# A change to a kernel

A Trainium2 kernel in raw Bass. Each change is traced through the code before it is run; then its result is given, and at the end why.

## The inputs

From the reference program:

~~~python
D_MODEL = 2048
BATCH = 1
SEQ = 512
DEPTH = 1
D_MIX = D_MODEL
ATTN_WIDTH = D_MIX // 2
LRU_WIDTH = D_MIX - ATTN_WIDTH
ATTN_HEAD_DIM = 128
ATTN_HEADS = ATTN_WIDTH // ATTN_HEAD_DIM
LRU_BLOCKS = 8
LRU_BLOCK_W = LRU_WIDTH // LRU_BLOCKS
CONV_W = 4
LRU_C = 8.0
Q_BLOCK = 128
NORM_EPS = 1e-6
N_IN = 3 * ATTN_WIDTH + ATTN_HEADS + ATTN_WIDTH + LRU_WIDTH + LRU_WIDTH
SPLITS = (ATTN_WIDTH, 2 * ATTN_WIDTH, 3 * ATTN_WIDTH, 3 * ATTN_WIDTH + ATTN_HEADS,
          4 * ATTN_WIDTH + ATTN_HEADS, 4 * ATTN_WIDTH + ATTN_HEADS + LRU_WIDTH)
kernel_name = "hymba_fox_rglru_parallel_heads"
_drawn_inputs = setup_inputs
def setup_inputs(seed: int = 0) -> dict:
    key = jax.random.key(seed)
    ks = jax.random.split(key, 16)
    f32 = jnp.float32
    x = jax.random.normal(ks[0], (BATCH, SEQ, D_MODEL), f32)
    norm_g = 1.0 + 0.01 * jax.random.normal(ks[1], (DEPTH, D_MODEL), f32)
    w_in = jax.random.normal(ks[2], (DEPTH, D_MODEL, N_IN), f32) * D_MODEL ** -0.5
    b_f = 2.0 + 0.5 * jax.random.normal(ks[3], (DEPTH, ATTN_HEADS), f32)
    conv_w = jax.random.normal(ks[4], (DEPTH, CONV_W, LRU_WIDTH), f32) * CONV_W ** -0.5
    conv_b = 0.01 * jax.random.normal(ks[5], (DEPTH, LRU_WIDTH), f32)
    w_rg = jax.random.normal(ks[6], (DEPTH, LRU_BLOCKS, LRU_BLOCK_W, LRU_BLOCK_W), f32) * LRU_BLOCK_W ** -0.5
    b_rg = 0.01 * jax.random.normal(ks[7], (DEPTH, LRU_WIDTH), f32)
    w_ig = jax.random.normal(ks[8], (DEPTH, LRU_BLOCKS, LRU_BLOCK_W, LRU_BLOCK_W), f32) * LRU_BLOCK_W ** -0.5
    b_ig = 0.01 * jax.random.normal(ks[9], (DEPTH, LRU_WIDTH), f32)
    a0 = jax.random.uniform(ks[10], (DEPTH, LRU_WIDTH), f32, minval=0.9, maxval=0.999)
    lru_lambda = jnp.log(a0) - jnp.log1p(-a0)
    attn_norm_g = 1.0 + 0.01 * jax.random.normal(ks[11], (DEPTH, ATTN_WIDTH), f32)
    lru_norm_g = 1.0 + 0.01 * jax.random.normal(ks[12], (DEPTH, LRU_WIDTH), f32)
    w_out = jax.random.normal(ks[13], (DEPTH, D_MIX, D_MODEL), f32) * D_MIX ** -0.5
    final_norm_g = 1.0 + 0.01 * jax.random.normal(ks[14], (D_MODEL,), f32)
    return {"x": x, "norm_g": norm_g, "w_in": w_in, "b_f": b_f, "conv_w": conv_w,
            "conv_b": conv_b, "w_rg": w_rg, "b_rg": b_rg, "w_ig": w_ig, "b_ig": b_ig,
            "lru_lambda": lru_lambda, "attn_norm_g": attn_norm_g, "lru_norm_g": lru_norm_g,
            "w_out": w_out, "final_norm_g": final_norm_g}
def setup_inputs(seed=0):
    import zlib
    import numpy as np
    out = dict(_drawn_inputs(seed))
    spreads = {}
    factors = {'norm_g': 6.482,
     'conv_b': 16.832,
     'b_rg': 60.085,
     'b_ig': 54.901,
     'attn_norm_g': 64.0,
     'lru_norm_g': 64.0,
     'final_norm_g': 31.045}
    for name, (base, spread) in spreads.items():
        noise = np.random.default_rng([zlib.crc32(name.encode()), seed]).standard_normal(out[name].shape)
        drawn = base * np.exp(spread * noise) if base else spread * noise
        out[name] = __import__('jax').numpy.asarray(drawn.astype(out[name].dtype))
    for name, factor in factors.items():
        out[name] = (out[name] * factor).astype(out[name].dtype)
    return out
~~~

## The kernel

This version passes the check below. Parts that the changes do not touch are left out, as marked.

~~~python
import concourse.bass as bass
from concourse import mybir
from contextlib import ExitStack
F32 = mybir.dt.float32
F32R = mybir.dt.float32r
ALU = mybir.AluOpType
ACT = mybir.ActivationFunctionType
AX_X = mybir.AxisListType.X
ds = bass.ds
P = 128
S = 512
TT = S // P
D = 2048
KC = D // P
W = D // 2
NH = W // P
EPS = 1e-6
SCALE = float(P) ** -0.5
LRU_C = 8.0
MASKED = -3.0e38
COL_Q, COL_K, COL_V = 0, W, 2 * W
COL_ZA = 3 * W + NH
COL_X = 4 * W + NH
COL_ZL = 5 * W + NH
RING = 4
CREDIT = RING
UCOLS = 1024
AHEAD = 3
VF = W + NH
A_GROUPS = 3
A_COLS = VF // A_GROUPS
A_FIRST = COL_V + (A_GROUPS - 1) * A_COLS
A_UNITS = 8
ROUNDS = 4
SLABS = 5
B_COLS = 2 * P
B_UNITS = 4
SLOTS = SLABS * B_UNITS
QUARTERS = 4
C_COLS = D // QUARTERS
C_UNITS = 8
N_A = A_GROUPS * A_UNITS
N_B = ROUNDS * SLOTS
N_C = QUARTERS * C_UNITS
B0 = N_A
C0 = N_A + N_B
TRI = [0, 128, 384, 768]
TRI_COLS = 1280
PT_AT = [0, 512, 1024, 896]
ATANH = [1.0 / 15, 1.0 / 13, 1.0 / 11, 1.0 / 9, 1.0 / 7, 1.0 / 5, 1.0 / 3]
V_CONVB, V_BR, V_BI, V_LAM, V_GA, V_GL, V_CONVW = range(7)
N_VEC = 10
def hybrid_layer(nc, x, norm_g, w_in, b_f, conv_w, conv_b, w_rg, b_rg, w_ig, b_ig, lru_lambda,
# ... lines 54 to 58 left out
    with ExitStack() as ctx:
        here = [-(-nc.sbuf_base // 32) * 32]
        def region(nbytes):
            at = here[0]
            here[0] += nbytes
            assert here[0] <= nc.sbuf_usable_end, here[0]
            return at
        def sb(name, shape, at, dt=F32):
            return nc.alloc_sbuf_tensor_at(name, shape, dt, offset=at, align_bytes=4)
        def own(name, shape, dt=F32):
            n = 4
            for s in shape[1:]:
                n *= s
            return sb(name, shape, region(n), dt)
        def sem(name):
            return ctx.enter_context(nc.semaphore(name))
# ... lines 75 to 83 left out
        at_v = region(4 * TT * VF)
        v_raw = sb("v_raw", [P, TT, VF], at_v)
        gain_out = sb("gain_out", [P, D], at_v)
        at_kq = region(8 * 4 * S)
# ... lines 88 to 95 left out
        gain_in = sb("gain_in", [P, D], at_kq)
        at_probs = region(2 * 4 * TRI_COLS)
        probs = sb("probs", [P, 2, TRI_COLS], at_probs)
        junk = sb("junk", [P, D], at_probs)
        at_pT = region(8 * TRI_COLS)
        pT_hi = sb("pT_hi", [P, TRI_COLS], at_pT, F32R)
        pT_lo = sb("pT_lo", [P, TRI_COLS], at_pT + 4 * TRI_COLS, F32R)
        first_hi = sb("first_hi", [P, 2, S], at_pT, F32R)
        first_lo = sb("first_lo", [P, 2, S], at_pT + 4 * TRI_COLS, F32R)
        vh_hi = own("vh_hi", [P, TT, P], F32R)
        vh_lo = own("vh_lo", [P, TT, P], F32R)
        gate_w = own("gate_w", [P, 4, P])
        neg_c = own("neg_c", [NH, S])
        at_neg_c = region(8 * S)
        neg_c_head = sb("neg_c_head", [P, 2, S], at_neg_c)
        gate_hi = sb("gate_hi", [P, 4, P], at_neg_c, F32R)
        gate_lo = sb("gate_lo", [P, 4, P], at_neg_c + 16 * P, F32R)
        neg_c_dram = nc.dram_tensor("neg_c_dram", (NH, S), F32, kind="Internal").ap()
        squares = own("squares", [P, 2, S])
        sum_sq = own("sum_sq", [P, 2, S])
        at_z = region(8 * S)
        z_sig = sb("z_sig", [P, 2, S], at_z)
        u_hi = sb("u_hi", [P, 2, S], at_kq + 12288, F32R)
        u_lo = sb("u_lo", [P, 2, S], at_z, F32R)
        ident = own("ident", [P, P])
        param = own("param", [P, N_VEC * NH])
        param_row = sb("param_row", [N_VEC * NH, P], at_probs + 4 * D)
        neg_ident = own("neg_ident", [NH, NH])
        ones_row = sb("ones_row", [1, P], at_v)
        gain_row = sb("gain_row", [1, D], at_v + 4 * P)
        ms_x0 = own("ms_x0", [P, 1])
        ones_col = own("ones_col", [P, 1])
        bf_all = own("bf_all", [P, NH])
        SPC = TT * NH + NH
        sp_in, sp_e, sp_s, sp_s2, sp_q = (
            sb(name, [P, SPC], at_probs + 4 * D + 4 * P + 4 * SPC * i)
            for i, name in enumerate(("sp_in", "sp_e", "sp_s", "sp_s2", "sp_q")))
        softp = own("softp", [P, SPC])
        s8 = own("s8", [P, NH])
        neg_s8 = own("neg_s8", [P, NH])
        ms_x = own("ms_x", [P, TT])
        rstd_x = own("rstd_x", [P, TT])
        cq = own("cq", [P, 2, TT])
        row_max = own("row_max", [P, 2, TT])
        row_sum = own("row_sum", [P, 2, TT])
        row_inv = own("row_inv", [P, 2, TT])
        rstd_g = own("rstd_g", [P, 2 * TT])
        ms_y = own("ms_y", [P, TT, QUARTERS])
        rstd_y = own("rstd_y", [P, TT])
        bank = ctx.enter_context(nc.psum_tensor("bank", [P, 8, S], F32))
        x_loaded = [sem(f"x_loaded{t}") for t in range(TT)]
        x_half_loaded = sem("x_half_loaded")
        x_half_squared = sem("x_half_squared")
        table_loaded = sem("table_loaded")
        gain_loaded = sem("gain_loaded")
        gain_spread = sem("gain_spread")
        gain_ready = sem("gain_ready")
        params_loaded = sem("params_loaded")
        raw_loaded = [sem(f"raw_loaded{s}") for s in range(RING)]
        gate_w_loaded = sem("gate_w_loaded")
        y_loaded = sem("y_loaded")
        gout_loaded = sem("gout_loaded")
        stored = sem("stored")
        consts_ready = sem("consts_ready")
        ident_zero = sem("ident_zero")
        x_squared = sem("x_squared")
        x_var = sem("x_var")
# ... lines 163 to 178 left out
        kq_hi_ready = sem("kq_hi_ready")
        kq_ready = sem("kq_ready")
        neg_c_ready = sem("neg_c_ready")
        neg_c_stored = sem("neg_c_stored")
        neg_c_loaded = [sem("neg_c_loaded0"), sem("neg_c_loaded1")]
        scores_done = sem("scores_done")
        cq_copied = sem("cq_copied")
        score_read = sem("score_read")
        biased = sem("biased")
        masked = sem("masked")
        row_maxed = sem("row_maxed")
        max_ready = sem("max_ready")
        exp_done = sem("exp_done")
# ... lines 192 to 240 left out
        def wait_alone(engine, semaphore, value):
            engine.wait_ge(semaphore, value).then_inc(waits_passed[engine is nc.sync], 1)
        KIND_A, KIND_B, KIND_C = (2, A_COLS), (KC // B_UNITS, B_COLS), (2, C_COLS)
        def slot(t, s, kind):
            return t[:, s, 0:kind[0] * kind[1]].rearrange("p (k n) -> p k n", k=kind[0])
        block = ctx.enter_context(nc.Block())
        @block.sync
        def _(sp):
            sp.dma_start(x_in[:, 0, 0:D // 2], x_tiles[0][:, 0:D // 2]).then_inc(x_half_loaded, 16)
            sp.dma_start(x_in[:, 0, D // 2:D], x_tiles[0][:, D // 2:D]).then_inc(x_loaded[0], 16)
            def fetch(s, kind, weights, row, col):
                rows = kind[0] * P
                sp.dma_start(slot(raw, s, kind), weights[row:row + rows, ds(col, kind[1])].rearrange(
                    "(k p) n -> p k n", p=P)).then_inc(raw_loaded[s], 16)
            for t in range(1, TT):
                sp.dma_start(x_in[:, t, :], x_tiles[t]).then_inc(x_loaded[t], 16)
                for u in {1: (0, 1), 2: (2, 3), 3: ()}[t]:
                    fetch(u, KIND_A, w_in2, 2 * P * u, A_FIRST)
            for row, src in enumerate((conv_b, b_rg, b_ig, lru_lambda, attn_norm_g, lru_norm_g)):
                sp.dma_start(param_row[row * NH:(row + 1) * NH, :], src[0].rearrange("(n p) -> n p", p=P)
                             ).then_inc(params_loaded, 16)
            sp.dma_start(param_row[V_CONVW * NH:N_VEC * NH, :],
                         conv_w[0].rearrange("k (n p) -> (k n) p", p=P)).then_inc(params_loaded, 16)
            sp.dma_start(bf_all[:], b_f[0].partition_broadcast(P)).then_inc(params_loaded, 16)
            def load(n, s, kind, weights, row, col):
                wait_alone(sp, lo_ready, n + 1)
                fetch(s, kind, weights, row, col)
            for u in range(RING, A_UNITS):
                load(u, u % RING, KIND_A, w_in2, 2 * P * u, A_FIRST)
            with sp.Fori(1, A_GROUPS) as g:
                for u in range(A_UNITS):
                    load(g * A_UNITS + u, u % RING, KIND_A, w_in2, 2 * P * u,
                         A_FIRST - g * A_COLS)
            with sp.Fori(0, ROUNDS) as g:
                for s, col in enumerate((COL_K, COL_Q, COL_X, COL_ZL, COL_ZA)):
                    for u in range(B_UNITS):
                        load(g * SLOTS + (B0 + s * B_UNITS + u), u % RING, KIND_B,
                             w_in2, 4 * P * u, g * B_COLS + col)
                    if s == 1:
                        wait_alone(sp, gates_done, g * 2 + 1)
                        sp.dma_start(gate_w[:, 0:2, :], w_rg[0][ds(g * 2, 2)].rearrange("b c d -> c b d")
                                     ).then_inc(gate_w_loaded, 16)
                        sp.dma_start(gate_w[:, 2:4, :], w_ig[0][ds(g * 2, 2)].rearrange("b c d -> c b d")
                                     ).then_inc(gate_w_loaded, 16)
            with sp.Fori(0, QUARTERS) as q:
                for u in range(C_UNITS):
                    load(q * C_UNITS + (C0 + u), u % RING, KIND_C,
                         w_out2, 2 * P * u, q * C_COLS)
            for t in range(TT):
                for part, cols in enumerate((slice(0, D - C_COLS), slice(D - C_COLS, D))):
                    sp.wait_ge(y_final, 2 * t + part + 1)
                    sp.dma_start(out_tiles[t][:, cols], y[:, t, cols]).then_inc(stored, 16)
            sp.wait_ge(stored, 2 * 16 * TT)
        @block.tensor
        def _(pe):
            def three(dst, a_hi, a_lo, b_hi, b_lo, start, stop):
                nc.tensor.matmul(dst, a_hi, b_hi, start=start, stop=False)
                nc.tensor.matmul(dst, a_hi, b_lo, start=False, stop=False)
                return nc.tensor.matmul(dst, a_lo, b_hi, start=False, stop=stop)
            pe.sem_inc(gates_done, 1)
            def turn_x(t):
                for b in range(4):
                    pe.wait_ge(xn_ready, 2 * t + b // 2 + 1)
                    if t >= 1:
                        pe.wait_ge(h_lo_ready, 4 * (t - 1) + b + 1)
                    for j in range(4):
                        k = 4 * b + j
                        mm = nc.tensor.transpose(bank[:, 4 + b, j * P:(j + 1) * P],
                                                 x_in[:, t, k * P:(k + 1) * P], ident[:])
                    mm.then_inc(x_turned, 1)
            def wide(dst, k, t, s, kk, kind, start, stop):
                if kind is KIND_C and k < 2:
                    hi, lo = first_hi[:, k], first_lo[:, k]
                else:
                    hi, lo = hT_hi[:, k], hT_lo[:, k]
                tok = slice(t * P, (t + 1) * P)
                return three(dst, hi[:, tok], lo[:, tok], slot(w_hi, s, kind)[:, kk, :],
                             slot(w_lo, s, kind)[:, kk, :], start, stop)
            pe.wait_ge(consts_ready, 1)
            pe.wait_ge(gain_loaded, 16)
            for b in range(4):
                nc.tensor.matmul(bank[:, b, :], ones_row[:, :], gain_row[:, b * S:(b + 1) * S], start=True,
                                 stop=True).then_inc(gain_spread, 1)
            turn_x(0)
            turn_x(1)
            for half in range(2):
                for t in range(TT):
                    if half == 0:
                        pe.wait_ge(h_lo_ready, 4 * (t + 1))
                        pe.wait_ge(gain_ready, 4)
                    for u in range(4 * half, 4 * half + 4):
                        pe.wait_ge(lo_ready, u + 1 + CREDIT)
                        for kk in range(2):
                            k = 2 * u + kk
                            mm = wide(bank[:, t, 0:A_COLS], k, t, u % RING, kk, KIND_A, k == 0, k == KC - 1)
                            if k == KC - 1 and t < TT - 1:
                                mm.then_inc(v_done, 1)
                        if t == TT - 1:
                            mm.then_inc(unit_used, 1)
                    if half == 0 and t < TT - 2:
                        turn_x(t + 2)
                    if half == 0 and t == TT - 1:
                        pe.wait_ge(params_loaded, 16 * 8)
                        nc.tensor.transpose(bank[:, 4, 0:N_VEC * NH], param_row[:, :],
                                            ident[0:N_VEC * NH, 0:N_VEC * NH]).then_inc(params_turned, 1)
            with pe.Fori(1, A_GROUPS) as g:
                for u in range(A_UNITS):
                    pe.wait_ge(lo_ready, g * A_UNITS + (u + 1 + CREDIT))
                    for kk in range(2):
                        k = 2 * u + kk
                        for t in range(TT):
# ... lines 352 to 354 left out
                            if k == KC - 1 and t < TT - 1:
                                mm.then_inc(v_done, 1)
                    mm.then_inc(unit_used, 1)
            pe.wait_ge(sp_ready, 1)
            for t in range(TT):
                mm = nc.tensor.transpose(bank[0:NH, 7, t * P:(t + 1) * P], softp[:, t * NH:(t + 1) * NH],
                                         ident[:])
            mm.then_inc(sp_turned, 1)
            pe.wait_ge(v_copied_act, 2 * A_GROUPS)
            pe.wait_ge(v_copied_dve, 2 * A_GROUPS)
            def unit(g, u, b0):
                pe.wait_ge(lo_ready, g * SLOTS + (B0 + u + 1 + CREDIT))
                hi, lo = slot(w_hi, u % RING, KIND_B), slot(w_lo, u % RING, KIND_B)
                for kk in range(4):
                    k = (u % B_UNITS) * 4 + kk
                    for c in range(2):
                        ch = slice(c * P, (c + 1) * P)
                        mm = three(bank[:, b0 + c, :], hi[:, kk, ch], lo[:, kk, ch], hT_hi[:, k, :],
                                   hT_lo[:, k, :], k == 0, k == KC - 1)
                mm.then_inc(unit_used, 1)
            def scores(g, c):
                if c == 0:
                    pe.wait_ge(za_read, g * 2 + 1)
                    pe.wait_ge(neg_c_ready, 1)
                pe.wait_ge(kq_ready, g * 4 + (3 + c))
                for i in range(TT):
                    if c == 1:
                        pe.wait_ge(score_read, g * 8 + (i + 1))
                    rows, keys = slice(i * P, (i + 1) * P), slice(0, (i + 1) * P)
                    mm = three(bank[:, 4 + i, keys], q_hi[:, c, rows], q_lo[:, c, rows], k_hi[:, c, keys],
                               k_lo[:, c, keys], True, True)
                    if i == 0:
                        for t in range(TT):
                            mm = nc.tensor.matmul(bank[:, 4, P + t:P + t + 1], neg_c[:, t * P:(t + 1) * P],
                                                  neg_ident[:, ds(g * 2 + c, 1)], start=True, stop=True)
                    mm.then_inc(scores_done, 1)
            def turn_probs(g, c):
                pe.wait_ge(probs_ready, g * 2 + (c + 1))
                if c == 0:
                    pe.wait_ge(score_read, g * 8 + 8)
                else:
                    pe.wait_ge(pT_ready, g * 6 + 3)
                for b, tiles in ((4, (0,)), (5, (1, 3)), (6, (2,))):
                    for j in tiles:
                        for i in range(j, TT):
                            at = PT_AT[j] - 512 * (b - 4) + (i - j) * P
                            mm = nc.tensor.transpose(bank[:, b, at:at + P],
                                                     probs[:, c, TRI[i] + j * P:TRI[i] + (j + 1) * P],
                                                     ident[:])
                    mm.then_inc(probs_turned, 1)
            def values(g, c):
                pe.wait_ge(pT_ready, g * 6 + 3 * (c + 1))
                pe.wait_ge(vh_ready, g * 2 + (c + 1))
                if c == 1:
                    pe.wait_ge(pv_read, g * 2 + 1)
                for j in range(TT):
                    cols = slice(PT_AT[j], PT_AT[j] + S - j * P)
                    mm = three(bank[:, 7, j * P:S], vh_hi[:, j, :], vh_lo[:, j, :], pT_hi[:, cols],
                               pT_lo[:, cols], j == 0, j == TT - 1)
                mm.then_inc(pv_done, 1)
            def gates(g, c):
                if c == 0:
                    pe.wait_ge(gate_ready, g + 1)
                    pe.wait_ge(u_split, g * 2 + 2)
                else:
                    pe.wait_ge(gates_read, g * 2 + 1)
                for gate in range(2):
                    mm = three(bank[:, gate, :], gate_hi[:, 2 * gate + c, :], gate_lo[:, 2 * gate + c, :],
                               u_hi[:, c, :], u_lo[:, c, :], True, True)
                mm.then_inc(gates_done, 1)
            with pe.Fori(0, ROUNDS) as g:
                for u in range(SLOTS):
# ... lines 427 to 441 left out
            for i in range(2 * TT):
                mm = nc.tensor.matmul(bank[:, 6, i:i + 1], sum_sq[:, i // TT, (i % TT) * P:(i % TT + 1) * P],
                                      ones_col[:, :], start=True, stop=True)
            mm.then_inc(ssq_done, 1)
            def project(q, units, tiles):
                for u in units:
# ... lines 448 to 450 left out
                    for kk in range(2):
                        k = 2 * u + kk
                        first, last = k % NH == 0, k % NH == NH - 1
                        for t in tiles:
# ... lines 455 to 460 left out
                            if last and t < TT - 1:
                                mm.then_inc(y_done, 1)
                    if TT - 1 in tiles:
                        mm.then_inc(unit_used, 1)
            with pe.Fori(0, QUARTERS - 1) as q:
                project(q, range(C_UNITS), range(TT))
# ... lines 467 to 470 left out
        def _(act):
            def activate(dst, src, f, **kw):
                return nc.scalar.activation(dst, src, f, **kw)
            def split_hi(n, s, cols, loads):
                act.wait_ge(raw_loaded[s], loads * 16)
                act.wait_ge(unit_used, n + 1)
                activate(w_hi[:, s, 0:cols], raw[:, s, 0:cols], ACT.Copy).then_inc(hi_ready, 1)
            act.sem_inc(unit_used, RING)
            act.dma_start(gain_row[:], norm_g).then_inc(gain_loaded, 16)
            act.wait_ge(consts_ready, 1)
            activate(rstd_x[:, 0:1], ones_col[:], ACT.Sqrt).then_inc(table_loaded, 1)
            act.wait_ge(table_loaded, 1)
            for b in range(4):
                act.wait_ge(gain_spread, b + 1)
                activate(gain_in[:, b * S:(b + 1) * S], bank[:, b, :], ACT.Copy).then_inc(gain_ready, 1)
            def square_x(t):
                if t == 0:
                    act.wait_ge(x_half_loaded, 16)
                    activate(junk[:, 0:D // 2], x_in[:, 0, 0:D // 2], ACT.Square, accum_out=ms_x0[:]
                             ).then_inc(x_half_squared, 1)
                    act.wait_ge(x_loaded[t], 16)
                    activate(junk[:, D // 2:D], x_in[:, 0, D // 2:D], ACT.Square, accum_out=ms_x[:, 0:1]
                             ).then_inc(x_squared, 1)
                    return
                act.wait_ge(x_loaded[t], 16)
                act.wait_ge(x_half_squared, 1)
                act.wait_ge(x_squared, t)
                activate(junk[:], x_in[:, t, :], ACT.Square, accum_out=ms_x[:, t:t + 1]
                         ).then_inc(x_squared, 1)
            def std_x(t):
                act.wait_ge(x_var, t + 1)
                activate(rstd_x[:, t:t + 1], rstd_x[:, t:t + 1], ACT.Sqrt).then_inc(x_std, 1)
            def h_hi(t):
                for b in range(4):
                    act.wait_ge(x_turned, 4 * t + b + 1)
                    activate(hT_hi[:, 4 * b:4 * b + 4, t * P:(t + 1) * P],
                             bank[:, 4 + b, :].rearrange("p (k n) -> p k n", k=4), ACT.Copy).then_inc(h_hi_ready, 1)
            for t in range(TT):
                square_x(t)
                std_x(t)
                if t >= 1:
                    h_hi(t - 1)
                if 1 <= t <= 2:
                    split_hi(2 * t - 2, 2 * t - 2, 2 * A_COLS, 1)
                    split_hi(2 * t - 1, 2 * t - 1, 2 * A_COLS, 1)
            h_hi(TT - 1)
            def split_ahead(n):
                split_hi(n, n % RING, 2 * A_COLS if n < N_A else UCOLS, n // RING + 1)
            def copy_v(g):
                col = (A_GROUPS - 1 - g) * A_COLS
                for t in (0, 2):
                    act.wait_ge(v_done, 3 * g + t + 1)
                    activate(v_raw[:, t, col:col + A_COLS], bank[:, t, 0:A_COLS], ACT.Copy
                             ).then_inc(v_copied_act, 1)
# ... lines 525 to 536 left out
            def split_round(g, u):
                n = B0 + u + AHEAD
                split_hi(g * SLOTS + n, n % RING, UCOLS, g * SLABS + (n // RING + 1))
            def to_hi(g, dst, b0, slot_end):
                act.wait_ge(unit_used, g * SLOTS + (B0 + slot_end + RING))
                for c in range(2):
                    activate(dst[:, c, :], bank[:, b0 + c, :], ACT.Copy).then_inc(kq_hi_ready, 1)
            def bias_scores(g, c):
                act.wait_ge(scores_done, g * 8 + (4 * c + 1))
                activate(cq[:, c, :], bank[:, 4, P:P + TT], ACT.Copy).then_inc(cq_copied, 1)
                act.wait_ge(cq_copied, g * 2 + (c + 1))
                for i in range(TT):
                    act.wait_ge(scores_done, g * 8 + (4 * c + i + 1))
                    activate(probs[:, c, TRI[i]:TRI[i] + (i + 1) * P], bank[:, 4 + i, 0:(i + 1) * P],
                             ACT.Identity, bias=cq[:, c, i:i + 1], scale=SCALE).then_inc(score_read, 1)
            def exp_scores(g, c):
                act.wait_ge(max_ready, g * 2 + (c + 1))
                for i in range(TT):
                    block_ = probs[:, c, TRI[i]:TRI[i] + (i + 1) * P]
                    activate(block_, block_, ACT.Exp, bias=row_max[:, c, i:i + 1],
                             accum_out=row_sum[:, c, i:i + 1]).then_inc(exp_done, 1)
            def pT_to_hi(g, c):
                for b, n in ((0, 512), (1, 512), (2, 256)):
                    act.wait_ge(probs_turned, g * 6 + (3 * c + b + 1))
                    activate(pT_hi[:, 512 * b:512 * b + n], bank[:, 4 + b, 0:n], ACT.Copy
                             ).then_inc(pT_hi_ready, 1)
            def head_v_hi(g, c):
                activate(vh_hi[:], v_raw[:, :, ds(g * 2 * P + c * P, P)], ACT.Copy
                         ).then_inc(vh_hi_ready, 1)
            def head_out(g, c):
                act.wait_ge(pv_done, g * 2 + (c + 1))
                activate(squares[:, c, :], bank[:, 7, :], ACT.Square).then_inc(squared, 1)
                activate(mix[:, ds(g * 2 + c, 1), :], bank[:, 7:8, :], ACT.Copy).then_inc(pv_read, 1)
            def column(vec, g, c):
                return param[:, ds(g * 2 + (vec * NH + c), 1)]
            act.wait_ge(neg_c_ready, 1)
            act.dma_start(neg_c_dram, neg_c[:]).then_inc(neg_c_stored, 16)
            act.wait_ge(neg_c_stored, 16)
            with act.Fori(0, ROUNDS) as g:
                for u in range(SLOTS):
                    split_round(g, u)
                    if u == 1:
# ... lines 579 to 594 left out
                    if u == 12:
# ... lines 596 to 602 left out
                        act.wait_ge(gate_w_loaded, g * 32 + 32)
                        activate(gate_hi[:], gate_w[:], ACT.Copy).then_inc(gate_hi_ready, 1)
                    if u == 13:
                        pT_to_hi(g, 1)
                        for c in range(2):
                            act.wait_ge(u_ready, g * 2 + (c + 1))
                            activate(u_hi[:, c, :], u_conv[:, c, :], ACT.Copy).then_inc(u_hi_ready, 1)
                    if u == 14:
                        head_out(g, 1)
# ... lines 612 to 618 left out
                    if u == 16:
# ... lines 620 to 624 left out
                        for c in range(2):
                            activate(decay[:, c, :], r_gate[:, c, :], ACT.Exp,
                                     scale=neg_s8[:, ds(g * 2 + c, 1)]).then_inc(decay_ready, 1)
                            activate(r_gate[:, c, :], r_gate[:, c, :], ACT.Tanh,
                                     scale=s8[:, ds(g * 2 + c, 1)])
# ... lines 630 to 632 left out
                    if u == 17:
                        for c in range(2):
                            act.wait_ge(mult_sq, g * 2 + (c + 1))
                            activate(r_gate[:, c, :], r_gate[:, c, :], ACT.Sqrt).then_inc(mult_ready, 1)
                    if u == 18:
                        for c in range(2):
# ... lines 639 to 642 left out
                        with act.If_eq(act.to_reg(g), ROUNDS - 1):
                            for k in range(2):
                                activate(first_hi[:, k, :], mix[:, k, :], ACT.Copy).then_inc(mix_hi_ready, 1)
                    if u == 19:
                        act.wait_ge(lru_done, g * 2 + 2)
# ... lines 648 to 651 left out
            def mix_hi(k):
                if k == NH - 2:
                    act.wait_ge(mixA_done, 2 * ROUNDS)
                activate(hT_hi[:, k, :], mix[:, k, :], ACT.Copy).then_inc(mix_hi_ready, 1)
            act.wait_ge(unit_used, C0 + RING)
            for u in range(C_UNITS):
# ... lines 658 to 664 left out
                if u == 1:
                    act.wait_ge(g_var, 1)
                    activate(rstd_g[:], rstd_g[:], ACT.Sqrt).then_inc(g_std, 1)
                if u == 4:
                    act.wait_ge(mix_ready, KC)
                    act.dma_start(y[:], x[0].rearrange("(t p) d -> p t d", p=P)).then_inc(y_loaded, 16)
                    act.dma_start(gain_out[:], final_norm_g.partition_broadcast(P)).then_inc(gout_loaded, 16)
            def square_y(q, after=None):
                for t in range(TT):
                    act.wait_ge(y_read, q * 8 + (8 + 4 + t + 1))
                    activate(junk[:, t * C_COLS:(t + 1) * C_COLS], y[:, t, ds(q * C_COLS, C_COLS)], ACT.Square,
                             accum_out=ms_y[:, t, ds(q, 1)]).then_inc(y_squared, 1)
                    if after:
                        after(t)
                act.wait_ge(y_squared, q * TT + TT)
# ... lines 680 to 690 left out
            def std_y(t):
                act.wait_ge(y_var, t + 1)
                activate(rstd_y[:, t:t + 1], rstd_y[:, t:t + 1], ACT.Sqrt).then_inc(y_std, 1)
            square_y(q, std_y)
        @block.gpsimd
        def _(pool):
            nc.gpsimd.memset(ident[:], 0.0).then_inc(ident_zero, 1)
            nc.gpsimd.memset(ones_col[:], 1.0)
            nc.gpsimd.memset(ones_row[:], 1.0)
            nc.gpsimd.memset(sum_sq[:], 0.0).then_inc(ident_zero, 1)
            pool.wait_ge(ident_zero, 2)
            nc.gpsimd.affine_select(out=ident[:], in_=ident[:], compare_op=ALU.not_equal, fill=1.0,
                                    base=0, pattern=[[-1, P]], channel_multiplier=1).then_inc(consts_ready, 1)
            for n in range(RING):
                pool.wait_ge(hi_ready, n + 1)
                nc.gpsimd.tensor_tensor(w_lo[:, n, 0:2 * A_COLS], raw[:, n, 0:2 * A_COLS],
                                        w_hi[:, n, 0:2 * A_COLS].bitcast(F32), ALU.subtract
                                        ).then_inc(lo_ready, 1)
            def mask(g, c):
                for i in range(TT):
                    wait_alone(pool, biased, g * 8 + (4 * c + i + 1))
                    at = TRI[i] + i * P
                    nc.gpsimd.affine_select(out=probs[:, c, at:at + P], in_=probs[:, c, at:at + P],
                                            compare_op=ALU.is_ge, fill=masked_fill, base=0,
                                            pattern=[[-1, P]], channel_multiplier=1).then_inc(masked, 1)
            def add_squares(g, group, c):
                pool.wait_ge(squared, g * 4 + (2 * group + c + 1))
                if c:
                    pool.wait_ge(sq_added, g * 4 + (2 * group + c))
                nc.gpsimd.tensor_tensor(sum_sq[:, group, :], sum_sq[:, group, :], squares[:, c, :],
                                        ALU.add).then_inc(sq_added, 1)
            masked_fill = nc.gpsimd.to_reg(MASKED)
            with pool.Fori(0, ROUNDS) as g:
                mask(g, 0)
                mask(g, 1)
                for group in range(2):
                    for c in range(2):
                        add_squares(g, group, c)
                pool.wait_ge(sq_added, g * 4 + 4)
            with pool.Fori(0, QUARTERS - 1) as q:
                pool.wait_ge(gout_loaded, 16)
                for t in range(TT):
                    pool.wait_ge(y_squared, q * TT + (t + 1))
                    chunk = y[:, t, ds(q * C_COLS, C_COLS)]
                    nc.gpsimd.tensor_tensor(chunk, chunk, gain_out[:, ds(q * C_COLS, C_COLS)], ALU.mult
                                            ).then_inc(y_gained, 1)
        @block.vector
        def _(dve):
            steps = [0]
            def step(ins):
                steps[0] += 1
                ins.then_inc(dve_step, 1)
                dve.wait_ge(dve_step, steps[0])
            def split_lo(n, s, cols):
                dve.wait_ge(hi_ready, n + 1)
                nc.vector.tensor_tensor(w_lo[:, s, 0:cols], raw[:, s, 0:cols], w_hi[:, s, 0:cols].bitcast(F32),
                                        ALU.subtract).then_inc(lo_ready, 1)
            def split_ahead(n):
                split_lo(n, n % RING, 2 * A_COLS if n < N_A else UCOLS)
# ... lines 750 to 752 left out
            def normalise(t):
                dve.wait_ge(x_squared, t + 1)
                if t == 0:
                    dve.wait_ge(x_half_squared, 1)
                    step(nc.vector.tensor_tensor(ms_x[:, 0:1], ms_x[:, 0:1], ms_x0[:], ALU.add))
                nc.vector.tensor_scalar(rstd_x[:, t:t + 1], ms_x[:, t:t + 1], 1.0 / D, EPS, ALU.mult,
                                        ALU.add).then_inc(x_var, 1)
                dve.wait_ge(x_std, t + 1)
                step(nc.vector.reciprocal(rstd_x[:, t:t + 1], rstd_x[:, t:t + 1]))
                dve.wait_ge(gain_ready, 4)
                for cols in (slice(0, D // 2), slice(D // 2, D)):
                    nc.vector.scalar_tensor_tensor(out=x_in[:, t, cols], in0=x_in[:, t, cols],
                                                   scalar=rstd_x[:, t:t + 1], in1=gain_in[:, cols],
                                                   op0=ALU.mult, op1=ALU.mult).then_inc(xn_ready, 1)
            def h_lo(t):
                for b in range(4):
                    dve.wait_ge(h_hi_ready, 4 * t + b + 1)
                    out_ = (slice(None), slice(4 * b, 4 * b + 4), slice(t * P, (t + 1) * P))
                    nc.vector.tensor_tensor(hT_lo[out_], bank[:, 4 + b, :].rearrange(
                        "p (k n) -> p k n", k=4), hT_hi[out_].bitcast(F32), ALU.subtract).then_inc(h_lo_ready, 1)
            for t in range(TT):
                normalise(t)
                if t >= 1:
                    h_lo(t - 1)
            h_lo(TT - 1)
            def softplus_begin():
                dve.wait_ge(v_copied_act, 2)
                dve.wait_ge(v_copied_dve, 2)
                dve.wait_ge(params_turned, 1)
                step(nc.vector.tensor_copy(param[:], bank[:, 4, 0:N_VEC * NH]))
                nc.vector.tensor_scalar(neg_ident[:], ident[0:NH, 0:NH], -1.0, None, ALU.mult)
                for t in range(TT):
                    nc.vector.tensor_tensor(sp_in[:, t * NH:(t + 1) * NH], v_raw[:, t, W:W + NH], bf_all[:],
                                            ALU.add)
                step(nc.vector.tensor_copy(sp_in[:, TT * NH:SPC], param[:, V_LAM * NH:(V_LAM + 1) * NH]))
                nc.vector.scalar_tensor_tensor(out=sp_e[:], in0=sp_in[:], scalar=-1.0, in1=sp_in[:],
                                               op0=ALU.mult, op1=ALU.min).then_inc(sp_neg, 1)
# ... lines 790 to 807 left out
            def copy_v(g, tiles):
                col = (A_GROUPS - 1 - g) * A_COLS
                for t in tiles:
                    if t == 3:
                        dve.wait_ge(unit_used, (g + 1) * A_UNITS + RING)
                    else:
                        dve.wait_ge(v_done, 3 * g + t + 1)
                    nc.vector.tensor_copy(v_raw[:, t, col:col + A_COLS], bank[:, t, 0:A_COLS]
                                          ).then_inc(v_copied_dve, 1)
# ... lines 817 to 832 left out
            def to_lo(g, b0, hi, lo, first):
                for c in range(2):
                    dve.wait_ge(kq_hi_ready, g * 4 + (first + c + 1))
                    nc.vector.tensor_tensor(lo[:, c, :], bank[:, b0 + c, :], hi[:, c, :].bitcast(F32),
                                            ALU.subtract).then_inc(kq_ready, 1)
            def head_v_lo(g, c):
                dve.wait_ge(vh_hi_ready, g * 2 + (c + 1))
                nc.vector.tensor_tensor(vh_lo[:], v_raw[:, :, ds(g * 2 * P + c * P, P)],
                                        vh_hi[:].bitcast(F32), ALU.subtract).then_inc(vh_ready, 1)
            def bias_keys(g, c):
                dve.wait_ge(neg_c_loaded[c], g * 16 + 16)
                for i in range(TT):
                    dve.wait_ge(score_read, g * 8 + (4 * c + i + 1))
                    row = probs[:, c, TRI[i]:TRI[i] + (i + 1) * P]
                    nc.vector.tensor_tensor(row, row, neg_c_head[:, c, 0:(i + 1) * P], ALU.add
# ... lines 848 to 855 left out
            def normalise_probs(g, c):
                dve.wait_ge(exp_done, g * 8 + (4 * c + 4))
                nc.vector.reciprocal(row_inv[:, c, :], row_sum[:, c, :]).then_inc(inv_ready, 1)
                dve.wait_ge(inv_ready, g * 2 + (c + 1))
                for i in range(TT):
                    row = probs[:, c, TRI[i]:TRI[i] + (i + 1) * P]
                    ins = nc.vector.tensor_scalar(row, row, row_inv[:, c, i:i + 1], None, ALU.mult)
                ins.then_inc(probs_ready, 1)
            def pT_to_lo(g, c):
                for b, n in ((0, 512), (1, 512), (2, 256)):
                    dve.wait_ge(pT_hi_ready, g * 6 + (3 * c + b + 1))
                    cols = slice(512 * b, 512 * b + n)
                    nc.vector.tensor_tensor(pT_lo[:, cols], bank[:, 4 + b, 0:n], pT_hi[:, cols].bitcast(F32),
                                            ALU.subtract).then_inc(pT_ready, 1)
            def column(vec, g, c):
                return param[:, ds(g * 2 + (vec * NH + c), 1)]
            def convolve(g):
                for back in range(1, 4):
                    for c in range(2):
                        if back == 1:
                            dve.wait_ge(u_begun, g * 2 + (c + 1))
                        else:
                            dve.wait_ge(taps, g * 4 + (2 * (back - 2) + c + 1))
                        nc.vector.scalar_tensor_tensor(
                            out=u_conv[:, c, back:S], in0=bank[:, c, 0:S - back],
                            scalar=column(V_CONVW + 3 - back, g, c), in1=u_conv[:, c, back:S],
                            op0=ALU.mult, op1=ALU.add).then_inc(u_ready if back == 3 else taps, 1)
            with dve.Fori(0, ROUNDS) as g:
                for u in range(SLOTS):
# ... lines 885 to 899 left out
                    if u == 12:
# ... lines 901 to 903 left out
                        nc.vector.tensor_tensor(gate_lo[:], gate_w[:], gate_hi[:].bitcast(F32),
                                                ALU.subtract).then_inc(gate_ready, 1)
                    if u == 13:
                        pT_to_lo(g, 1)
                        for c in range(2):
                            dve.wait_ge(u_hi_ready, g * 2 + (c + 1))
                            nc.vector.tensor_tensor(u_lo[:, c, :], u_conv[:, c, :], u_hi[:, c, :].bitcast(F32),
                                                    ALU.subtract).then_inc(u_split, 1)
                    if u == 15:
                        for c in range(2):
# ... lines 914 to 960 left out
            def mix_lo(k):
                dve.wait_ge(mix_hi_ready, k + 1)
                nc.vector.tensor_tensor(hT_lo[:, k, :], mix[:, k, :], hT_hi[:, k, :].bitcast(F32),
                                        ALU.subtract).then_inc(mix_ready, 1)
            def add_half(q, half, tiles=range(TT)):
                for t in tiles:
# ... lines 967 to 1024 left out
_INS = ['x', 'norm_g', 'w_in', 'b_f', 'conv_w', 'conv_b', 'w_rg', 'b_rg', 'w_ig', 'b_ig', 'lru_lambda',
        'attn_norm_g', 'lru_norm_g', 'w_out', 'final_norm_g']
def kernel(**inputs):
# ... lines 1028 to 1032 left out
    for name in _INS:
        a = np.ascontiguousarray(inputs[name])
        arrays[f"in_{name}_dram"] = a
        args.append(nc.dram_tensor(f"in_{name}_dram", a.shape, mybir.dt.from_np(a.dtype),
                                   kind="ExternalInput").ap())
    args.append(nc.dram_tensor("out_dram", inputs['x'].shape, F32, kind="ExternalOutput").ap())
# ... lines 1039 to 1042 left out
~~~

## The check

Each version is built for the chip and then run in the instruction-level simulator with its race detector on. The run must end, and the outputs must be finite and agree with the reference within bounds. A version can fail by a data race, a semaphore race, a deadlock, NaN or inf, wrong values, a read of memory that it has not written, or a refusal by the build. The simulator fills memory that was never written with NaN and refuses most reads of bytes that still belong to an earlier tile. The race detector takes semaphore waits and drains, with what follows from them, as order. Queue order serves between TensorE's matmuls and transposes, except in the row-tile case below; on another engine it does not order a compute instruction's write after an earlier compute instruction's read, whatever the distance. It also counts as data races, when nothing orders them, two engines on one PSUM bank and 32-partition quadrant, reads included; two matmuls from different row tiles of one tiling mode into one bank and quadrant; and two Pool instructions in which different Q7 cores both read or both write the same 16 partitions, the cores being counted from each operand's start partition. A wait on an engine's compute instruction covers its earlier compute instructions. Most reads of SBUF or PSUM bytes last written under another tensor's name are refused, padding included.

## Change 1, to the kernel above

~~~diff
--- before.py
+++ after.py
@@ -120,9 +120,12 @@
         ident = own("ident", [P, P])
         param = own("param", [P, N_VEC * NH])
         param_row = sb("param_row", [N_VEC * NH, P], at_probs + 4 * D)
-        neg_ident = own("neg_ident", [NH, NH])
-        ones_row = sb("ones_row", [1, P], at_v)
-        gain_row = sb("gain_row", [1, D], at_v + 4 * P)
+        upper = sb("upper", [P, P], at_probs + 2 * 4 * TRI_COLS - 4 * P)
+        ones = sb("ones", [P, P], at_neg_c)
+        ones_row = sb("ones_row", [1, P], at_v + 4 * D, F32R)
+        gain_row = sb("gain_row", [1, D], at_v)
+        gain_hi = sb("gain_hi", [1, D], at_kq + 4 * D, F32R)
+        gain_lo = sb("gain_lo", [1, D], at_v + 4 * (D + P), F32R)
         ms_x0 = own("ms_x0", [P, 1])
         ones_col = own("ones_col", [P, 1])
         bf_all = own("bf_all", [P, NH])
@@ -135,7 +138,7 @@
         neg_s8 = own("neg_s8", [P, NH])
         ms_x = own("ms_x", [P, TT])
         rstd_x = own("rstd_x", [P, TT])
-        cq = own("cq", [P, 2, TT])
+        cq = own("cq", [P, TT, NH])
         row_max = own("row_max", [P, 2, TT])
         row_sum = own("row_sum", [P, 2, TT])
         row_inv = own("row_inv", [P, 2, TT])
@@ -148,8 +151,11 @@
         x_half_squared = sem("x_half_squared")
         table_loaded = sem("table_loaded")
         gain_loaded = sem("gain_loaded")
+        gain_hi_ready = sem("gain_hi_ready")
+        gain_lo_ready = sem("gain_lo_ready")
         gain_spread = sem("gain_spread")
-        gain_ready = sem("gain_ready")
+        gain_ready_act = sem("gain_ready_act")
+        gain_ready_dve = sem("gain_ready_dve")
         params_loaded = sem("params_loaded")
         raw_loaded = [sem(f"raw_loaded{s}") for s in range(RING)]
         gate_w_loaded = sem("gate_w_loaded")
@@ -182,6 +188,7 @@
         neg_c_stored = sem("neg_c_stored")
         neg_c_loaded = [sem("neg_c_loaded0"), sem("neg_c_loaded1")]
         scores_done = sem("scores_done")
+        c_summed = sem("c_summed")
         cq_copied = sem("cq_copied")
         score_read = sem("score_read")
         biased = sem("biased")
@@ -317,17 +324,21 @@
                 return three(dst, hi[:, tok], lo[:, tok], slot(w_hi, s, kind)[:, kk, :],
                              slot(w_lo, s, kind)[:, kk, :], start, stop)
             pe.wait_ge(consts_ready, 1)
-            pe.wait_ge(gain_loaded, 16)
             for b in range(4):
-                nc.tensor.matmul(bank[:, b, :], ones_row[:, :], gain_row[:, b * S:(b + 1) * S], start=True,
-                                 stop=True).then_inc(gain_spread, 1)
+                cols = slice(b * S, (b + 1) * S)
+                pe.wait_ge(gain_hi_ready, b + 1)
+                nc.tensor.matmul(bank[:, b, :], ones_row[:, :], gain_hi[:, cols], start=True, stop=False)
+                pe.wait_ge(gain_lo_ready, b + 1)
+                nc.tensor.matmul(bank[:, b, :], ones_row[:, :], gain_lo[:, cols], start=False, stop=True
+                                 ).then_inc(gain_spread, 1)
             turn_x(0)
             turn_x(1)
             for half in range(2):
                 for t in range(TT):
                     if half == 0:
                         pe.wait_ge(h_lo_ready, 4 * (t + 1))
-                        pe.wait_ge(gain_ready, 4)
+                        pe.wait_ge(gain_ready_act, 2)
+                        pe.wait_ge(gain_ready_dve, 2)
                     for u in range(4 * half, 4 * half + 4):
                         pe.wait_ge(lo_ready, u + 1 + CREDIT)
                         for kk in range(2):
@@ -360,6 +371,11 @@
                 mm = nc.tensor.transpose(bank[0:NH, 7, t * P:(t + 1) * P], softp[:, t * NH:(t + 1) * NH],
                                          ident[:])
             mm.then_inc(sp_turned, 1)
+            nc.tensor.matmul(bank[:, 6, 0:TT * NH], upper[:, :], softp[:, 0:TT * NH], start=True, stop=False)
+            for back in range(1, TT):
+                mm = nc.tensor.matmul(bank[:, 6, back * NH:TT * NH], ones[:, :],
+                                      softp[:, 0:(TT - back) * NH], start=False, stop=back == TT - 1)
+            mm.then_inc(c_summed, 1)
             pe.wait_ge(v_copied_act, 2 * A_GROUPS)
             pe.wait_ge(v_copied_dve, 2 * A_GROUPS)
             def unit(g, u, b0):
@@ -376,6 +392,7 @@
                 if c == 0:
                     pe.wait_ge(za_read, g * 2 + 1)
                     pe.wait_ge(neg_c_ready, 1)
+                    pe.wait_ge(cq_copied, 1)
                 pe.wait_ge(kq_ready, g * 4 + (3 + c))
                 for i in range(TT):
                     if c == 1:
@@ -383,10 +400,6 @@
                     rows, keys = slice(i * P, (i + 1) * P), slice(0, (i + 1) * P)
                     mm = three(bank[:, 4 + i, keys], q_hi[:, c, rows], q_lo[:, c, rows], k_hi[:, c, keys],
                                k_lo[:, c, keys], True, True)
-                    if i == 0:
-                        for t in range(TT):
-                            mm = nc.tensor.matmul(bank[:, 4, P + t:P + t + 1], neg_c[:, t * P:(t + 1) * P],
-                                                  neg_ident[:, ds(g * 2 + c, 1)], start=True, stop=True)
                     mm.then_inc(scores_done, 1)
             def turn_probs(g, c):
                 pe.wait_ge(probs_ready, g * 2 + (c + 1))
@@ -477,12 +490,14 @@
                 activate(w_hi[:, s, 0:cols], raw[:, s, 0:cols], ACT.Copy).then_inc(hi_ready, 1)
             act.sem_inc(unit_used, RING)
             act.dma_start(gain_row[:], norm_g).then_inc(gain_loaded, 16)
-            act.wait_ge(consts_ready, 1)
-            activate(rstd_x[:, 0:1], ones_col[:], ACT.Sqrt).then_inc(table_loaded, 1)
+            act.wait_ge(ident_zero, 2)
+            activate(rstd_x[:, 0:1], ones[:, 0:1], ACT.Sqrt).then_inc(table_loaded, 1)
+            activate(ones_row[:], ones[0:1, :], ACT.Copy)
             act.wait_ge(table_loaded, 1)
+            act.wait_ge(gain_loaded, 16)
             for b in range(4):
-                act.wait_ge(gain_spread, b + 1)
-                activate(gain_in[:, b * S:(b + 1) * S], bank[:, b, :], ACT.Copy).then_inc(gain_ready, 1)
+                cols = slice(b * S, (b + 1) * S)
+                activate(gain_hi[:, cols], gain_row[:, cols], ACT.Copy).then_inc(gain_hi_ready, 1)
             def square_x(t):
                 if t == 0:
                     act.wait_ge(x_half_loaded, 16)
@@ -508,6 +523,10 @@
             for t in range(TT):
                 square_x(t)
                 std_x(t)
+                if t == 0:
+                    for b in (2, 3):
+                        act.wait_ge(gain_spread, b + 1)
+                        activate(gain_in[:, b * S:(b + 1) * S], bank[:, b, :], ACT.Copy).then_inc(gain_ready_act, 1)
                 if t >= 1:
                     h_hi(t - 1)
                 if 1 <= t <= 2:
@@ -542,13 +561,10 @@
                 for c in range(2):
                     activate(dst[:, c, :], bank[:, b0 + c, :], ACT.Copy).then_inc(kq_hi_ready, 1)
             def bias_scores(g, c):
-                act.wait_ge(scores_done, g * 8 + (4 * c + 1))
-                activate(cq[:, c, :], bank[:, 4, P:P + TT], ACT.Copy).then_inc(cq_copied, 1)
-                act.wait_ge(cq_copied, g * 2 + (c + 1))
                 for i in range(TT):
                     act.wait_ge(scores_done, g * 8 + (4 * c + i + 1))
                     activate(probs[:, c, TRI[i]:TRI[i] + (i + 1) * P], bank[:, 4 + i, 0:(i + 1) * P],
-                             ACT.Identity, bias=cq[:, c, i:i + 1], scale=SCALE).then_inc(score_read, 1)
+                             ACT.Identity, bias=cq[:, i, ds(g * 2 + c, 1)], scale=SCALE).then_inc(score_read, 1)
             def exp_scores(g, c):
                 act.wait_ge(max_ready, g * 2 + (c + 1))
                 for i in range(TT):
@@ -569,6 +585,10 @@
                 activate(mix[:, ds(g * 2 + c, 1), :], bank[:, 7:8, :], ACT.Copy).then_inc(pv_read, 1)
             def column(vec, g, c):
                 return param[:, ds(g * 2 + (vec * NH + c), 1)]
+            act.wait_ge(c_summed, 1)
+            activate(cq[:], bank[:, 6, 0:TT * NH].rearrange("p (t h) -> p t h", t=TT), ACT.Copy, scale=-1.0
+                     ).then_inc(cq_copied, 1)
+            act.wait_ge(cq_copied, 1)
             act.wait_ge(neg_c_ready, 1)
             act.dma_start(neg_c_dram, neg_c[:]).then_inc(neg_c_stored, 16)
             act.wait_ge(neg_c_stored, 16)
@@ -695,12 +715,14 @@
         @block.gpsimd
         def _(pool):
             nc.gpsimd.memset(ident[:], 0.0).then_inc(ident_zero, 1)
-            nc.gpsimd.memset(ones_col[:], 1.0)
-            nc.gpsimd.memset(ones_row[:], 1.0)
-            nc.gpsimd.memset(sum_sq[:], 0.0).then_inc(ident_zero, 1)
+            nc.gpsimd.memset(ones[:], 1.0).then_inc(ident_zero, 1)
             pool.wait_ge(ident_zero, 2)
             nc.gpsimd.affine_select(out=ident[:], in_=ident[:], compare_op=ALU.not_equal, fill=1.0,
                                     base=0, pattern=[[-1, P]], channel_multiplier=1).then_inc(consts_ready, 1)
+            nc.gpsimd.affine_select(out=upper[:], in_=ones[:], compare_op=ALU.is_ge, fill=0.0,
+                                    base=0, pattern=[[1, P]], channel_multiplier=-1).then_inc(consts_ready, 1)
+            nc.gpsimd.memset(ones_col[:], 1.0).then_inc(consts_ready, 1)
+            nc.gpsimd.memset(sum_sq[:], 0.0).then_inc(consts_ready, 1)
             for n in range(RING):
                 pool.wait_ge(hi_ready, n + 1)
                 nc.gpsimd.tensor_tensor(w_lo[:, n, 0:2 * A_COLS], raw[:, n, 0:2 * A_COLS],
@@ -759,8 +781,8 @@
                                         ALU.add).then_inc(x_var, 1)
                 dve.wait_ge(x_std, t + 1)
                 step(nc.vector.reciprocal(rstd_x[:, t:t + 1], rstd_x[:, t:t + 1]))
-                dve.wait_ge(gain_ready, 4)
-                for cols in (slice(0, D // 2), slice(D // 2, D)):
+                for cols, gain_ready in ((slice(0, D // 2), gain_ready_dve), (slice(D // 2, D), gain_ready_act)):
+                    dve.wait_ge(gain_ready, 2)
                     nc.vector.scalar_tensor_tensor(out=x_in[:, t, cols], in0=x_in[:, t, cols],
                                                    scalar=rstd_x[:, t:t + 1], in1=gain_in[:, cols],
                                                    op0=ALU.mult, op1=ALU.mult).then_inc(xn_ready, 1)
@@ -770,6 +792,14 @@
                     out_ = (slice(None), slice(4 * b, 4 * b + 4), slice(t * P, (t + 1) * P))
                     nc.vector.tensor_tensor(hT_lo[out_], bank[:, 4 + b, :].rearrange(
                         "p (k n) -> p k n", k=4), hT_hi[out_].bitcast(F32), ALU.subtract).then_inc(h_lo_ready, 1)
+            for b in range(4):
+                cols = slice(b * S, (b + 1) * S)
+                dve.wait_ge(gain_hi_ready, b + 1)
+                nc.vector.tensor_tensor(gain_lo[:, cols], gain_row[:, cols], gain_hi[:, cols].bitcast(F32),
+                                        ALU.subtract).then_inc(gain_lo_ready, 1)
+            for b in range(2):
+                dve.wait_ge(gain_spread, b + 1)
+                nc.vector.tensor_copy(gain_in[:, b * S:(b + 1) * S], bank[:, b, :]).then_inc(gain_ready_dve, 1)
             for t in range(TT):
                 normalise(t)
                 if t >= 1:
@@ -780,7 +810,6 @@
                 dve.wait_ge(v_copied_dve, 2)
                 dve.wait_ge(params_turned, 1)
                 step(nc.vector.tensor_copy(param[:], bank[:, 4, 0:N_VEC * NH]))
-                nc.vector.tensor_scalar(neg_ident[:], ident[0:NH, 0:NH], -1.0, None, ALU.mult)
                 for t in range(TT):
                     nc.vector.tensor_tensor(sp_in[:, t * NH:(t + 1) * NH], v_raw[:, t, W:W + NH], bf_all[:],
                                             ALU.add)
~~~

### Trace

1. The hunks in order.
- Allocations: `neg_ident` is dropped. `upper` sits at at_probs+9728, `ones` at at_neg_c, `ones_row` (F32R) at at_v+8192, `gain_row` at at_v, `gain_hi` at at_kq+8192 and `gain_lo` at at_v+8704.
- `cq` becomes [P, TT, NH].
- Semaphores: `gain_hi_ready`, `gain_lo_ready`, `gain_ready_act`, `gain_ready_dve` and `c_summed` are new.
- PE: the gain broadcast becomes two F32R matmuls per bank 0..3. Its wait on `gain_ready` is split in two. Five matmuls' worth of prefix sum goes into bank 6. `scores` loses its cq matmuls and gains a wait on `cq_copied`.
- Act: makes `ones_row` and `gain_hi`, copies gain banks 2 and 3, copies `cq` once, and reads `cq` as a bias by head.
- Pool: memsets `ones`, builds `upper`, and moves two memsets under `consts_ready`.
- DVE: makes `gain_lo`, copies gain banks 0 and 1, and waits per half in `normalise`.

2. `upper` placement. The probs region is 2*4*1280 = 10240 bytes. `junk` takes 0..8192, `param_row` 8192..8704, and with SPC = 40 the five sp buffers take 800 bytes, 8704..9504. `upper` takes 9728..10240. Its only overlap is `probs`, first written by Act in `bias_scores`, which comes after Act's `act.wait_ge(c_summed, 1)`. The PE reads are done by then, so this closes.

3. `ones` placement. It takes at_neg_c..+512, shared with `neg_c_head` and `gate_hi`. `gate_hi` is written in the Act round loop, behind `c_summed`. The `neg_c_head` load lies in omitted lines, but its source `neg_c_dram` is stored by Act only after that same wait. Readers before that are Act at the start (behind `ident_zero` 2), Pool (same wait) and PE.

4. Is `upper` ordered before PE reads it? PE waits at the start on `consts_ready` 1, which covers `ident` but not `upper`. Pool then issues the first four `w_lo` subtractions with `lo_ready` after building `upper`; PE's group A waits need those increments, so the read is covered. The `ones_col` and `sum_sq` memsets also precede those Pool instructions.

5. Prefix sum. The first matmul, `start=True`, writes columns 0..31 of bank 6. back=1 adds columns 8..31 from softp 0..23, back=2 adds 16..31, and back=3 adds 24..31 with stop. Widths agree: 24, 16, 8. `upper` keeps 1 where column minus partition is at least 0, so as lhsT it gives an inclusive sum over earlier tokens. Act's copy with scale -1 gives the old sign, and bias `cq[:, i, ds(g*2+c, 1)]` is [P, 1]. The copy is ordered by `c_summed`, and PE's round writes of banks 4..7 in `scores` sit behind `cq_copied`. This is sound.

6. `at_v` region, in bytes. `at_v = region(4 * TT * VF)`, with VF = 1024+8 = 1032, gives 16512 bytes. `gain_row` takes 0..8192. `ones_row` takes 8192..8704. `gain_lo` starts at 4*(2048+128) = 8704 and is 4*2048 = 8192 bytes long, so it ends at 16896. That is 384 bytes past the region. The next allocation is `at_kq = region(8 * 4 * S)`, and `region` adds no padding, so at_kq = at_v+16512. `gain_lo[0, 1952:2048]` therefore has the same bytes as at_kq..+384 on partition 0.

7. Who else holds these bytes? `gain_in = sb("gain_in", [P, D], at_kq)`: partition 0, elements 0..95, hence its block 0. `gain_hi` at at_kq+8192 ends at +16384, exactly the region's end, so that one is clean.

8. Is the shared range ordered? DVE writes `gain_lo` for b = 0, 1, 2, 3 and increments `gain_lo_ready` to 4. Elements 1952..2047 are in block 3 (1536..2047). PE reads them in `nc.tensor.matmul(bank[:, b, :], ones_row[:, :], gain_lo[:, cols], start=False, stop=True)` at b = 3, after `gain_lo_ready` 4. DVE next runs `dve.wait_ge(gain_spread, b + 1)` with b = 0, value 1, and then copies bank 0 into `gain_in[:, 0:512]`, on all partitions.

9. `gain_spread` 1 means only that PE's b = 0 pair has completed. The b = 3 matmul gives `gain_spread` 4, and nothing in DVE's path to its first copy waits for more than 1. The engines are independent processors that synchronise only through semaphores, as the Trainium skill's Architecture page says. So the PE read of `gain_lo` block 3 and the DVE write of `gain_in` block 0 are unordered. Both follow DVE's last subtraction, and neither follows the other.

10. Can another wait order them? Act copies banks 2 and 3 after `gain_spread` 3 and 4, but DVE waits on `gain_ready_act` only later, in `normalise`. DVE's `gain_hi_ready` waits concern Act's writes, not PE. PE's own wait on `gain_ready_dve` comes after turn_x, later than the read. No path exists in either direction. The access is a write against a read on the same partition 0 bytes.

11. Form of the failure. If the write came first in the run, PE would read bytes last written under `gain_in`, and the low part would be wrong. With the read starting as soon as `gain_lo_ready` is 4, while DVE starts a fresh copy, the read probably comes first and only the missing order is seen. The detector flags the pair on either timing.

12. Remaining places. Gain banks 0..3 are each written by PE and read by one engine after the matching `gain_spread`, so no PSUM conflict there. PE's later writes of banks 0..3 wait for `gain_ready_act` 2 and `gain_ready_dve` 2. `ones_row` is written by Act before `gain_hi_ready` 1, which PE awaits. F32R operands are written by Act or DVE compute, and both matmul operands are F32R. DVE's read of `gain_row` follows the DMA through Act's `gain_loaded` wait and `gain_hi_ready`. `softplus_end` is left out, and the line removed from `softplus_begin` wrote only `neg_ident`.

13. Weighing. The prefix sum, `cq` and the constants close. The 384-byte overrun of `gain_lo` into `gain_in` does not: DVE's copy of bank 0 and PE's b = 3 low matmul touch the same bytes with no ordering semaphore. It is met near the kernel's start and exists on every schedule. A data race is the forecast.

Verdict before the run: it fails with a data race (chance of passing: 4 in 100).

### Result

The version failed with a data race.

~~~text
RaceCondition: Single-core race (core 0)
WRITE(gain_in_67) without proper synchronization with prior op WRITE(gain_lo_94) which is DVE instruction #4, but this WRITE is only synchronized with DVE instructions through #1.
Prior Instruction I-3224 : DVE TensorTensor wait:S[gain_hi_ready]>=4 out=[dt.float32r@gain_lo_94_set+1536:[[2048, 1], [1, 512]]] in=[dt.float32@gain_row_92_set+1536:[[2048, 1], [1, 512]], dt.float32@gain_hi_93_set+1536:[[2048, 1], [1, 512]]] op=AluOpType.subtract  update:S[gain_lo_ready]++1
Current Instruction I-3226 : DVE TensorCopy wait:S[gain_spread]>=1 out=[dt.float32@gain_in_67_set:[[2048, 128], [1, 512]]] in=[dt.float32@bank_set:[[4096, 128], [1, 512]]]  update:S[gain_ready_dve]++1
~~~

## Trying a fix

Steps 6 to 8 found the overlap. The message names its write pair: `gain_lo_94` block 3, DVE #4, against the `gain_in_67` copy, covered through #1 by `gain_spread` 1. Separate bytes are needed: `ones_row` moves beside `ones`, so `gain_lo` fits inside `at_v`.

~~~diff
--- before.py
+++ after.py
@@ -123,8 +123,8 @@
         upper = sb("upper", [P, P], at_probs + 2 * 4 * TRI_COLS - 4 * P)
         ones = sb("ones", [P, P], at_neg_c)
-        ones_row = sb("ones_row", [1, P], at_v + 4 * D, F32R)
+        ones_row = sb("ones_row", [1, P], at_neg_c + 4 * P, F32R)
         gain_row = sb("gain_row", [1, D], at_v)
         gain_hi = sb("gain_hi", [1, D], at_kq + 4 * D, F32R)
-        gain_lo = sb("gain_lo", [1, D], at_v + 4 * (D + P), F32R)
+        gain_lo = sb("gain_lo", [1, D], at_v + 4 * D, F32R)
         ms_x0 = own("ms_x0", [P, 1])
         ones_col = own("ones_col", [P, 1])
~~~

`gain_lo` now takes bytes 8192 to 16384 of the 16512-byte region, clear of `gain_in`. `ones_row` takes 512 to 1024 of the 4096 bytes at `at_neg_c`, beside `ones`; PE reads it before the prefix sum, so whatever orders `neg_c_head` after `ones` orders it too. No semaphore count or total changes. The remaining risk is a second fault in left-out lines, such as another tenant of `at_neg_c` or an early write to bank 6. A pass is likely. Chance of passing: 86 in 100.

The patched version read memory that it had not written, or went out of bounds.

~~~text
RuntimeError: Attempt to read data for sbuf tensor ones_90 (id: 47) accessed memory that's potentially conflicting with
  - neg_c_head_78 (line 67, 
~~~

### A second try, on top of the first

The overlap behind the race message is no longer reported; a second fault that it hid now shows. The message, which is cut, refuses a read of `ones_90` because its bytes conflict with `neg_c_head_78`. Both start at `at_neg_c`, where the change put `ones`. Its last readers are the prefix matmuls with `ones[:, :]`, which PE issues after `sp_turned`. A left-out line likely writes `neg_c_head` before them, perhaps while preparing `neg_c`, so step 3's reliance on `neg_c_stored` does not hold. `ones` needs bytes with no tenant until `c_summed`, and `ones_row` should leave that region too. At `at_pT` the tenants are printed: `pT_hi` is first written by Act in `pT_to_hi`, after its wait on `c_summed`. No fresh space is spent there.

~~~diff
--- before.py
+++ after.py
@@ -122,6 +122,6 @@
         param_row = sb("param_row", [N_VEC * NH, P], at_probs + 4 * D)
         upper = sb("upper", [P, P], at_probs + 2 * 4 * TRI_COLS - 4 * P)
-        ones = sb("ones", [P, P], at_neg_c)
-        ones_row = sb("ones_row", [1, P], at_neg_c + 4 * P, F32R)
+        ones = sb("ones", [P, P], at_pT)
+        ones_row = sb("ones_row", [1, P], at_pT + 4 * P, F32R)
         gain_row = sb("gain_row", [1, D], at_v)
         gain_hi = sb("gain_hi", [1, D], at_kq + 4 * D, F32R)
~~~

`ones` and `ones_row` take bytes 0 to 1024 of the 10240-byte `at_pT` region. Act, Pool and PE finish reading them before `c_summed`, and Act writes `pT_hi` only after waiting for it; the same writes of `pT_hi` replace every such byte before it is read. The allocation total stays as it is. What remains is an unseen early use of these tensors, or a fault further on in bank 6, `upper` or `cq`. A pass is likelier than not. Chance of passing: 83 in 100.

The patched version passed the check.

The run confirms, in the simulator only since the patched version was not run on a chip, that moving `gain_lo`, `ones` and `ones_row` together cures both reported faults. They add no wait and keep the prefix sum and the split gain broadcast. The second cause's left-out early write of `neg_c_head` was a guess, marked as likely; the pass shows only that `ones` is safe at `at_pT`. Moving `ones_row` out of `at_neg_c` was not tested alone. The first try called separate bytes needed, but a DVE wait for `gain_spread` 4 before its first copy would also order that copy after the last write and the last read of `gain_lo`. The second try said that step 3 relied on `neg_c_stored`; step 3 relied on Act storing `neg_c_dram` after `c_summed`. That order bounds only the load from `neg_c_dram`, not another write of `neg_c_head`.

## Why change 1 failed

The rule is the check's: a semaphore wait or an explicit drain must cover the earlier write, and DVE queue order does not serve. Before the change no `gain_lo` existed, and `gain_row` ended at at_v + 8704, inside its region.

The second rule is the check's too: most reads of bytes last written under another tensor's name are refused. Before the change no tensor of ones shared bytes with `neg_c_head`. A shared placement holds only if no write of the other tenant can fall between the write of `ones` and its last read.

For the DVE write pair alone the Trainium skill's VectorE queue is strict FIFO, so no harm on a chip is shown. But PE's b = 3 read of `gain_lo` is also unordered against the copy. By the skill's Architecture page the engines are independent, and unsynchronised access to the same memory is a real hazard. A chip could feed gain values in as low parts. That pair was not reported.

The trace in hindsight. The forecast was right. Step 6, with step 7, decided it by the 384-byte overrun.

Step 9, "Both follow DVE's last subtraction", is false for the copy by the check's order, and exactly that write pair was reported. Steps 9 and 13 named the PE read against the copy, which is likely a second race and was not reported.

Step 1, "Five matmuls' worth of prefix sum", is false: one `upper` matmul plus back = 1, 2, 3 makes four.

Step 3 rested partly on the left-out load of `neg_c_head`, and step 13 counted the constants as closed. The first try's run refused a read of `ones` over `neg_c_head`, so the placement at `at_neg_c` was a second fault that the race hid. The first try's forecast had relied on the same order. The patched version has neither overlap.

To carry over. When a scratch tensor is placed by hand inside another region, add its offset and length against the region's end. For any overlap, check earlier writes on the same engine as well as other engines' reads, since a semaphore value of 1 covers only what preceded that increment. Where a tenant's first write is not in view, do not count the shared placement as safe.
